# A change to a kernel

A Trainium2 kernel in raw Bass. Each change is traced through the code before it is run; then its result is given, and at the end why.

## The inputs

From the reference program:

~~~python
D_MODEL = 1024
BATCH = 1
SEQ = 256
DEPTH = 2
N_MEM = 256
EPS = 1e-6
NEG_INF = -1e30
HEAD_DIM = 64
ROPE_DIM = HEAD_DIM // 4
ROPE_THETA = 500000.0
A_HEADS = 8
A_WIDTH = A_HEADS * HEAD_DIM
MOBA_BLOCK = 256
MOBA_TOPK = 3
MOBA_QCHUNK = 32
B_GROUPS = 8
B_WIDTH = B_GROUPS * HEAD_DIM
GMLP_CHUNK = 128
GLA_HEADS = 4
GLA_DK = (D_MODEL // 2) // GLA_HEADS
GLA_DV = D_MODEL // GLA_HEADS
GLA_LOWRANK = 16
GLA_TAU = 16.0
GLA_CHUNK = 64
X_HEADS = 4
X_HEAD_DIM = D_MODEL // X_HEADS
D_FF = -(-8 * D_MODEL // (3 * 256)) * 256
EV_IN = 3 * A_WIDTH + 2 * B_WIDTH
OD_IN = 2 * GLA_HEADS * GLA_DK + 2 * GLA_HEADS * GLA_DV
GRID_W = 64
CTX_LEN = 256
N_MIXERS = 3
N_HEADS = 16
N_KV_HEADS = 4
HEAD_DIM_2 = D_MODEL // N_HEADS
Q_PER_KV = N_HEADS // N_KV_HEADS
QKV_DIM = (N_HEADS + 2 * N_KV_HEADS) * HEAD_DIM_2
ATTN_SCALE = HEAD_DIM_2 ** -0.5
ROPE_THETA_2 = 10000.0
BLOCK_Q = 128
WINDOW = 128
NA_WIN_H = 8
NA_WIN_W = 16
N_GROUPS = 4
EXPERTS_PER_GROUP = 8
TOP_K_IN_GROUP = 2
def setup_inputs(seed=0):
    out = dict(first_inputs(seed))
    for name, value in second_inputs(seed + 1).items():
        if name != "x":
            out[name + "_2"] = value
    return out
def setup_inputs(seed=0):
    import zlib
    import numpy as np
    out = dict(_drawn_inputs(seed))
    spreads = {}
    factors = {'norm_mem_q': 6.74,
     'norm_mem_kv': 5.951,
     'ev_q_gain': 8.0,
     'ev_k_gain': 8.0,
     'ev_b_s': 3.166,
     'ev_ln_g': 4.764,
     'ev_ln_b': 8.0,
     'od_b_g': 8.0,
     'od_o_gain': 3.105,
     'xa_q_gain': 5.734,
     'xa_k_gain': 6.839,
     'b_ada_2': 2.804,
     'g_attn_2': 8.0,
     'sink_a_2': 8.0,
     'gq_b_2': 8.0,
     'gk_b_2': 8.0,
     'b_group_2': 21.111,
     'b_router_2': 7.339}
    for name, (base, spread) in spreads.items():
        noise = np.random.default_rng([zlib.crc32(name.encode()), seed]).standard_normal(out[name].shape)
        drawn = base * np.exp(spread * noise) if base else spread * noise
        out[name] = jnp.asarray(drawn.astype(out[name].dtype))
    for name, factor in factors.items():
        out[name] = (out[name] * factor).astype(out[name].dtype)
    return out
~~~

## The kernel

This version passes the check below. Parts that the changes do not touch are left out, as marked.

~~~python
from contextlib import ExitStack
import numpy as np
import concourse.bass as bass
from concourse import mybir
F32 = mybir.dt.float32
F32R = mybir.dt.float32r
I32 = mybir.dt.int32
U32 = mybir.dt.uint32
ALU = mybir.AluOpType
ACT = mybir.ActivationFunctionType
AX = mybir.AxisListType.X
P = 128
D = 1024
KD = D // P
NB = 512
# ... lines 16 to 20 left out
EV_HEADS, HD = 8, 64
GL_HEADS, GL_DK, GL_DV, GL_CHUNK, GL_TAU = 4, 128, 256, 64, 16.0
X_HEADS, X_HD = 4, 256
# ... lines 24 to 27 left out
Q_HEADS, KV_HEADS = 16, 4
# ... lines 29 to 34 left out
C_IDENT, C_TRIL, C_CHUNK, C_SAME, C_BEFORE, C_ONES = (P * i for i in range(6))
# ... lines 36 to 45 left out
C_ALL = C_POW + 20
def shape_constants():
    c = np.zeros((P, C_ALL), np.float32)
    i = np.arange(P)
    row, col = i[:, None], i[None, :]
# ... lines 51 to 66 left out
    inv = (np.float32(10000.0) ** (-np.arange(16, dtype=np.float32) / np.float32(16))).astype(np.float32)
# ... lines 68 to 77 left out
class Tally:
    def __init__(self):
        self.made, self.seen, self.latest = {}, {}, None
    def up(self, sem, by=1):
        self.made[id(sem)] = self.made.get(id(sem), 0) + by
        self.latest = (sem, self.made[id(sem)])
        return sem, by
    def last(self):
        return self.latest
    def count(self, sem):
        return self.seen.get(id(sem), 0)
    def next(self, sem, n=1):
        self.seen[id(sem)] = self.seen.get(id(sem), 0) + n
        return sem, self.seen[id(sem)]
def build_program(nc, I, out, upto="all", dbg=None):
    with ExitStack() as ctx:
        def sb(name, shape, dt=F32):
            return ctx.enter_context(nc.sbuf_tensor("sb_" + name, shape, dt))
        def sem(name):
            return ctx.enter_context(nc.semaphore(name))
        bank = [ctx.enter_context(nc.psum_tensor(f"bank{b}", [P, NB], F32)) for b in range(8)]
        T0, T1, S0, S1 = 4, 5, 6, 7
# ... lines 100 to 103 left out
        with ExitStack() as plain:
            *ring, hb, hT, A = (plain.enter_context(nc.sbuf_tensor("sb_" + n, shapes[n], F32)) for n in shapes)
        rounded = {"sb_" + n: ctx.enter_context(nc.sbuf_tensor(f"sb_{n}_rounded", shapes[n], F32R)) for n in shapes}
        def rnd(ap):
            return bass.AP(rounded[ap.tensor.name], ap.offset, ap.ap)
        def whole(ap):
            return rnd(ap).bitcast(F32)
        xs = sb("xs", [P, 4, D])
        bc = sb("bc", [P, 3, D])
        cst = sb("cst", [P, C_ALL])
        st = sb("st", [P, 256])
# ... lines 115 to 119 left out
        ident = cst[:, C_IDENT:C_IDENT + P]
        hTf = hT[:].rearrange("p a b -> p (a b)")
        DR = {"mod": nc.dram_tensor("scratch_mod", [2, 2, MODW], F32, kind="Internal").ap(),
              "tok": nc.dram_tensor("scratch_tokens", [512, D], F32, kind="Internal").ap(),
              "tab": [nc.dram_tensor(f"scratch_table{l}", [N_EXP * CAP, 1], F32, kind="Internal").ap() for l in range(2)],
              "y": [nc.dram_tensor(f"scratch_y{l}", [1024, D], F32, kind="Internal").ap() for l in range(2)]}
        s = {n: sem(n) for n in (
            "act_back", "act_done", "act_go", "act_step", "ctx_loaded", "dest_ready", "dve_step", "e_ready",
            "es_ready", "fin_ready", "gla_dve", "h_ready", "idx_ready", "in_loaded",
# ... lines 129 to 142 stand in the diff
        moe = [loop_sems(l) for l in range(2)]
        stream = []
        first = {}
        def dense(name, w, rows, cols, widths=None):
            first[name] = len(stream)
            kr = rows // P
            for n in range(cols // NB):
                for k0 in range(0, kr, KD):
                    k1 = min(k0 + KD, kr)
                    src = w[k0 * P:k1 * P, n * NB:(n + 1) * NB].rearrange("(k p) n -> p k n", p=P)
# ... lines 153 to 217 left out
        at_s = hTf[:, 0:1024].rearrange("p (b n) -> p b n", b=2)
        at_e = hTf[:, 1024:2048].rearrange("p (b n) -> p b n", b=2)
# ... lines 220 to 226 left out
        gl_kT = view(9216, GL_HEADS, 2 * P)
        gl_ks = view(10240, 2, 2, NB)
        gl_S = hTf[:, 0:3072].rearrange("p (h n v) -> p h n v", h=GL_HEADS, n=3)
        gl_att = hTf[:, 3072:3584].rearrange("p (b i) -> p b i", b=4)
        gl_o = gl_p[:, :, 0:D]
# ... lines 232 to 237 stand in the diff
        def low(lo, t, k0=0, k1=KD):
            v, off = lo
            return v[:, k0:k1, (off + t) * P:(off + t + 1) * P]
        mx = view(0, 2, D)
        mxT = view(2048, 2, KD, P)
# ... lines 243 to 260 left out
        sink8, sink1 = st[:, 176:192], st[:, 192:208]
# ... lines 262 to 269 left out
        for t in range(2):
            for h in range(EV_HEADS):
                nk = (t + 1) * P
                ev_jobs.append(dict(
                    scores=[(0, nk, [(heads_T(ev_T, h, t, P), heads_T(ev_T, EV_HEADS + h, 0, nk))])], nk=nk,
                    mask=cst[:, C_WIN0 + (1 - t) * P:C_WIN0 + 2 * P], scale=HD ** -0.5, sink=None,
                    values=[ev_p[:, k, 2 * NB + h * HD:2 * NB + (h + 1) * HD] for k in range(t + 1)],
                    out=ev_o[:, t, h * HD:(h + 1) * HD]))
        xa_jobs = []
        for t in range(2):
            for h in range(X_HEADS):
                xa_jobs.append(dict(
                    scores=[(0, 2 * P, [(xa_qT[:, 2 * h + k, t * P:(t + 1) * P], xa_kT[:, 2 * h + k, :]) for k in range(2)])],
                    nk=2 * P, mask=None, scale=X_HD ** -0.5, sink=None,
                    values=[xa_v[:, k, h * X_HD:(h + 1) * X_HD] for k in range(2)],
                    out=xa_o[:, t, h * X_HD:(h + 1) * X_HD]))
        def joint_jobs(l, t):
            jobs = []
            for h in range(Q_HEADS):
                g = h // (Q_HEADS // KV_HEADS)
                rot, plain = j_qT[0:HD, 0, h, :], j_qT[0:HD, 1, h, :]
                parts = [(2 * P, 2 * P, [(plain, heads_T(j_kT, g, 2, 2 * P))])]
                tiles = [2, 3]
                if t < 2:
                    parts.insert(0, (0, 2 * P, [(rot, heads_T(j_kT, g, 0, 2 * P))]))
                    tiles = [0, 1, 2, 3]
                else:
                    parts = [(0, 2 * P, parts[0][2])]
# ... lines 298 to 305 stand in the diff
        def _(sp):
            c = Tally()
            sp.dma_start(xs[:, 0:2, :], I["x"][0].rearrange("(t p) d -> p t d", p=P)).then_inc(s["x_loaded"], 16)
            sp.dma_start(xs[:, 2:4, :], I["mem"][0].rearrange("(t p) d -> p t d", p=P)).then_inc(s["x_loaded"], 16)
            def load(n):
                k, cols, src = stream[n]
                dst = slot_of(n)
                if cols == "gu":
                    dst = ring[n % LAND][:].rearrange("p (k two n) -> p k two n", k=KD, two=2)
                if n >= LAND:
                    sp.wait_ge(s["w_used"], n - LAND + 1)
                if cols == "gu":
                    for half in range(2):
                        sp.dma_start(dst[:, :, half, :], src[:, :, half, :]).then_inc(landed[n % LAND], 16)
                else:
                    for k0, k1 in halves(n):
                        sp.dma_start(dst[:, k0:k1, :], src[:, k0:k1, :]).then_inc(landed[n % LAND], 16)
            def experts(l):
                m = moe[l]
                w3 = I["w_gate_2"][l], I["w_up_2"][l], I["w_down_2"][l]
                def fetch(part, j, e):
                    q = 3 * j + part
                    src = w3[part][e:e + 1, :, :] if isinstance(e, int) else w3[part][bass.ds(e, 1), :, :]
                    src = src.rearrange("o (k p) n -> p (o k) n", p=P)
                    dst = ring[q][:].rearrange("p (k n) -> p k n", k=src.shape[1])
                    sp.dma_start(dst, src).then_inc(m[f"landed{q}"], 16)
# ... lines 332 to 347 left out
                steps = less_2 + 2
                expert_steps(sp, less_2, pair)
                sp.wait_ge(m["pe_y_hi"], steps * 2)
# ... lines 351 to 357 left out
            if on("all"):
                sp.wait_ge(*c.next(s["fin_ready"]))
                sp.dma_start(out[0].rearrange("(t p) d -> p t d", p=P), hb[:, 0:2, :]).then_inc(s["out_done"], 16)
# ... lines 361 to 365 left out
            sp.wait_ge(s["out_done"], 16 if dbg is None else 32)
        @block.tensor
        def _(pe):
            c = Tally()
            busy = {}
            def claim(b):
                if b in busy:
                    pe.wait_ge(*busy[b])
            def publish(ins, b, reader, until=None):
                ins.then_inc(*c.up(full[reader][b]))
                busy[b] = until or c.next(free[reader][b])
# ... lines 377 to 381 left out
            def products(b, n, part, xs_of, lo_of, start, stop, rows=P):
                pe.wait_ge(s["w_lo"], 2 * n + part + 1)
# ... lines 384 to 408 left out
            def hT_settled():
                claim(T0)
                claim(T1)
# ... lines 412 to 424 left out
            pe.wait_ge(*c.next(s["prep_ready"]))
# ... lines 426 to 430 left out
            def attention(jobs):
                n = len(jobs)
                e0 = c.count(s["e_ready"])
                for j in range(n + 2):
                    if j < n:
                        sc = S0 + j % 2
                        claim(sc)
                        for col, width, pairs in jobs[j]["scores"]:
                            for m, (a, b) in enumerate(pairs):
                                ins = pe.matmul(bank[sc][:, col:col + width], a, b, start=m == 0, stop=m == len(pairs) - 1)
                        publish(ins, sc, "d", None if jobs[j]["mask"] is not None else (s["e_ready"], e0 + j + 1))
                    if 1 <= j <= n:
                        i = j - 1
                        pe.wait_ge(*c.next(s["e_ready"]))
                        b = T0 + i % 2
                        claim(b)
                        for k in range(jobs[i]["nk"] // P):
                            ins = pe.transpose(bank[b][:, k * P:(k + 1) * P], at_e[:, i % 2, k * P:(k + 1) * P], ident)
                        publish(ins, b, "ad"[i % 2])
                    if j >= 2:
                        i = j - 2
                        pe.wait_ge(*eT_copied[i])
                        claim(i % 2)
                        v = jobs[i]["values"]
                        for k in range(len(v)):
                            ins = pe.matmul(bank[i % 2][:, 0:v[k].shape[-1]], at_eT[:, i % 2, k, :], v[k],
                                            start=k == 0, stop=k == len(v) - 1)
                        publish(ins, i % 2, "d")
# ... lines 459 to 464 stand in the diff
                    claim(b)
                    for k in range(4):
                        ins = pe.transpose(bank[b][0:HD, k * P:(k + 1) * P], src(4 * g + k), ident)
                    publish(ins, b, "ad"[(g + n_b) % 2])
            def out_tiles(src, tiles):
                for b in (0, 1):
                    claim(b)
                for t in tiles:
                    transpose_tile(src[:, t, :], split=True)
            def even_mixer():
# ... lines 475 to 477 left out
                for t in (1, 0):
                    pe.wait_ge(*c.next(s["prep_ready"]))
                    transpose_heads(lambda h: ev_p[:, t, h * HD:(h + 1) * HD], 16)
                pe.wait_ge(*c.next(s["prep_ready"]))
                transpose_tile(ev_ws.rearrange("p g j -> p (g j)"))
                hT_settled()
                for t in range(2):
                    pe.wait_ge(*c.next(s["prep_ready"]))
# ... lines 486 to 496 left out
            def cross(l):
# ... lines 498 to 501 left out
                for src in (xa_k, xa_q):
                    for t in range(2):
                        pe.wait_ge(*c.next(s["prep_ready"]))
# ... lines 505 to 549 left out
            def linear_attention():
# ... lines 551 to 581 left out
                for t in range(2):
                    pe.wait_ge(*c.next(s["prep_ready"]))
# ... lines 584 to 608 left out
                for t in range(2):
                    pe.wait_ge(*c.next(s["prep_ready"]))
# ... lines 611 to 627 left out
            def joint(l):
# ... lines 629 to 638 left out
                for t in range(4):
                    pe.wait_ge(*c.next(s["prep_ready"]))
                    transpose_heads(lambda h: jq[:, t, D + h * HD:D + (h + 1) * HD], KV_HEADS, nb)
                    nb += 1
                for t in range(4 if l == 0 else 2):
                    if t < 2:
                        pe.wait_ge(*c.next(s["prep_ready"]))
                        transpose_heads(lambda h: hb[:, 0, h * HD:(h + 1) * HD], Q_HEADS)
                    else:
# ... lines 648 to 656 stand in the diff
                if tiles == 4:
                    norm(2, split=False)
                hT_settled()
                pe.wait_ge(*c.next(s["small_l"], 64))
                for t in range(tiles):
                    claim(t)
                    for k in range(KD):
                        ins = pe.matmul(bank[t][:, 0:36], hT[:, k, t * P:(t + 1) * P], mw[:, k, :], start=k == 0, stop=k == KD - 1)
# ... lines 665 to 683 left out
            def experts(l):
# ... lines 685 to 687 left out
                steps = less_2 + 2
                for b in range(8):
                    claim(b)
                def turn_rows(j, e, landed_rows):
                    pe.wait_ge(m[f"rows{j}"], landed_rows * 16)
                    pe.sem_inc(s["pe_passed"], 1)
                    for k in range(KD):
                        ins = pe.transpose(bank[T0 + j][:, k * ROWS:(k + 1) * ROWS], mx[0:ROWS, j, k * P:(k + 1) * P], ident[0:ROWS, 0:ROWS])
                    ins.then_inc(m["pe_xT"], 1)
                def hidden(j, e, part):
                    slot = ring[3 * j + part][:].rearrange("p (k n) -> p k n", k=KD)
                    for h in range(2):
                        pe.wait_ge(m["w_lo"], e * 4 + 2 * part + h + 1)
# ... lines 701 to 705 left out
                    ins.then_inc(m[("pe_gate", "pe_up")[part]], 1)
                def turn_act(j, e):
                    pe.wait_ge(m["acted"], e + 1)
                    pe.sem_inc(s["pe_passed"], 1)
                    for k in range(4):
                        ins = pe.transpose(bank[2 * j][:, k * ROWS:(k + 1) * ROWS], mact[0:ROWS, j, k * P:(k + 1) * P], ident[0:ROWS, 0:ROWS])
                    ins.then_inc(m["pe_aT"], 1)
# ... lines 713 to 738 left out
                pe.wait_ge(m["y_lo"], steps * 2)
                pe.wait_ge(m["y_hi"], steps * 2)
# ... lines 741 to 760 left out
        def _(act):
            c = Tally()
            def take(b):
                act.wait_ge(*c.next(full["a"][b]))
            def release(ins, b):
                ins.then_inc(*c.up(free["a"][b]))
            def copy_out(b, dst, src=None):
                take(b)
                release(act.activation(dst, bank[b][:, :] if src is None else src, ACT.Copy), b)
            def lo_chunks(dst):
                copy_out(T0, dst, bank[T0][:, :].rearrange("p (k n) -> p k n", k=4))
            def flag(sem_):
                act.wait_ge(*c.last())
                act.activation(st[:, 60:61], cst[:, 0:1], ACT.Copy).then_inc(*c.up(sem_))
            def high(b, dst, n=4):
                take(b)
                act.activation(rnd(dst), bank[b][:, 0:n * P].rearrange("p (k n) -> p k n", k=n), ACT.Copy).then_inc(*c.up(s["x_hi"]))
            def turned(cols):
                for t in cols:
                    for half, b in enumerate((T0, T1)):
                        high(b, hT[:, 4 * half:4 * half + 4, t * P:(t + 1) * P])
            def split(n, used=True):
# ... lines 783 to 785 left out
                for k0, k1 in halves(n):
                    act.activation(rnd(high_of(n)[:, k0:k1, :]), slot_of(n)[:, k0:k1, :], ACT.Copy).then_inc(*c.up(s["w_hi"]))
            def ahead(n):
                if n + 1 not in moe_at.values():
                    split(n + 1)
            def norm(cols):
                c.next(s["h_ready"], len(cols))
                turned(cols)
            def attention(jobs):
# ... lines 795 to 817 stand in the diff
                        copy_out(T0, dst(4 * g), bank[T0][0:HD, :].rearrange("p (k n) -> p k n", k=4))
            act.wait_ge(s["in_loaded"], 64)
            act.activation(silu_c, cond, ACT.Silu).then_inc(*c.up(s["act_done"]))
            act.wait_ge(*c.next(s["act_go"]))
            act.wait_ge(*c.last())
            act.activation(rnd(silu_s[:, :, 0:2]), silu_c, ACT.Copy).then_inc(*c.up(s["act_back"]))
            split(0)
            split(1)
            act.wait_ge(*c.next(s["act_go"]))
# ... lines 827 to 889 left out
            def linear_attention():
# ... lines 891 to 902 left out
                for t in range(2):
                    act.wait_ge(*c.next(s["act_go"]))
                    v = hb[:, t, NB:2 * NB]
                    act.activation(v, v, ACT.Exp, scale=-1.0).then_inc(*c.up(s["act_step"]))
                    act.wait_ge(*c.last())
                    act.activation(v, v, ACT.Ln, bias=1.0).then_inc(*c.up(s["act_back"]))
                k = 1.0 / GL_TAU
                for t in range(2):
                    take(S0)
                    act.activation(gl_b[:, t, :], bank[S0][:, :], ACT.Copy).then_inc(*c.up(s["act_back"]))
                    take(T0)
                    release(act.activation(dec[:, t, :, :].rearrange("p h c -> p (h c)"), bank[T0][:, 0:8], ACT.Exp, scale=k), T0)
                    act.wait_ge(*c.next(s["act_go"]))
                    act.wait_ge(*c.last())
                    act.activation(gl_b[:, t, :], bank[S0][:, :], ACT.Exp, scale=-k).then_inc(*c.up(s["act_step"]))
                    release(act.activation(hb[:, t, 0:NB], bank[S0][:, :], ACT.Exp, scale=k), S0)
                    v = hb[:, t, NB:2 * NB]
                    act.activation(v, v, ACT.Exp, scale=k).then_inc(*c.up(s["act_back"]))
# ... lines 921 to 932 left out
            def joint(l):
# ... lines 934 to 942 left out
                else:
                    for i in range(2):
                        ahead(first["qkv1"] + i)
                        copy_out((2 * i) % 4, jq[:, 0, i * NB:(i + 1) * NB])
                    ahead(first["qkv1"] + 2)
                    for t in (0, 2):
                        copy_out(t, jq[:, t, 2 * NB:3 * NB])
                flag(s["proj_act"])
                for t in range(4):
                    heads_out(lambda h: j_kT[0:HD, h:h + 4, t * P:(t + 1) * P], KV_HEADS, t)
                for t in range(4 if l == 0 else 2):
# ... lines 954 to 961 stand in the diff
                for t in range(tiles):
                    act.wait_ge(*c.next(s["h_ready"]))
                    act.dma_start(DR["tok"][t * P:(t + 1) * P, :], hb[:, t % 2, :]).then_inc(s[f"tok_stored{t % 2}"], 16)
                    lo_chunks(hT[:, 0:4, t * P:(t + 1) * P])
                for _ in range(2):
                    act.wait_ge(*c.next(s["act_go"]))
                    n = 4 * tiles if _ == 0 else tiles
                    v = st[:, (32, 48)[_]:(32, 48)[_] + n]
                    act.activation(v, v, ACT.Exp).then_inc(*c.up(s["act_back"]))
            def experts(l):
# ... lines 972 to 977 left out
                steps = less_2 + 2
                def high_w(j, part, landed_w):
                    act.wait_ge(m[f"landed{3 * j + part}"], landed_w * 16)
                    slot = ring[3 * j + part][:].rearrange("p (h k n) -> p h k n", h=2, k=KD // 2)
                    for h in range(2):
                        act.activation(rnd(mwh[2 * part + h]), slot[:, h, :, :], ACT.Copy).then_inc(m["w_hi"], 1)
                def high_x(j, e):
                    act.wait_ge(m["pe_xT"], e + 1)
                    act.activation(rnd(mxT[:, j, :, 0:ROWS]), bank[T0 + j][:, :].rearrange("p (k n) -> p k n", k=KD), ACT.Copy).then_inc(m["x_hi"], 1)
                def y_lo(j, e):
                    act.wait_ge(m["pe_y_lo"], e + 1)
                    since(act, m["my_free"], e - 1)
                    act.activation(my[0:ROWS, j, 0:NB], bank[S0][0:ROWS, :], ACT.Copy).then_inc(m["y_lo"], 1)
                def pair(i, last):
                    for j in range(2):
                        e = i * 2 + j
                        more = not (last and j == 1)
                        act.wait_ge(m["pe_gate"], e + 1)
                        since(act, m["acted"], e - 1)
                        act.activation(msil[0:ROWS, j, :], bank[2 * j][ROWS:P, :], ACT.Copy).then_inc(m["gate_low"], 1)
# ... lines 998 to 1001 left out
                        act.wait_ge(m["pe_up"], e + 1)
                        since(act, m["acted"], e)
                        act.activation(mup[0:ROWS, :], bank[2 * j + 1][ROWS:P, :], ACT.Copy).then_inc(m["up_low"], 1)
# ... lines 1005 to 1034 left out
        def _(dve):
            c = Tally()
            def step(ins):
                ins.then_inc(*c.up(s["dve_step"]))
                dve.wait_ge(*c.last())
            def settle():
                dve.wait_ge(*c.last())
            def take(b):
                dve.wait_ge(*c.next(full["d"][b]))
            def release(ins, b):
                ins.then_inc(*c.up(free["d"][b]))
            def flag(sem_):
                step(dve.tensor_copy(st[:, 61:62], cst[:, 0:1]))
                dve.tensor_copy(st[:, 62:63], cst[:, 0:1]).then_inc(*c.up(sem_))
                settle()
            def copy_out(b, dst, src=None):
                take(b)
                release(dve.tensor_copy(dst, bank[b][:, :] if src is None else src), b)
# ... lines 1053 to 1060 left out
            def low_parts(b, lo_dst, hi_src, n=4):
                dve.wait_ge(*c.next(s["x_hi"]))
                release(dve.tensor_tensor(rnd(lo_dst), bank[b][:, 0:n * P].rearrange("p (k n) -> p k n", k=n), whole(hi_src), ALU.subtract), b)
            def turned(tiles, lo=LO2):
                for t in tiles:
                    for half, b in enumerate((T0, T1)):
                        low_parts(b, low(lo, t, 4 * half, 4 * half + 4), hT[:, 4 * half:4 * half + 4, t * P:(t + 1) * P])
            def split(n):
                for q, (k0, k1) in enumerate(halves(n)):
                    dve.wait_ge(s["w_hi"], 2 * n + q + 1)
                    w = slot_of(n)[:, k0:k1, :]
                    dve.tensor_tensor(rnd(w), w, whole(high_of(n)[:, k0:k1, :]), ALU.subtract).then_inc(*c.up(s["w_lo"]))
# ... lines 1073 to 1075 left out
            def norm(tiles, gain, shift=None, stored=None, lo=LO2):
                settle()
                for i, t in enumerate(tiles):
                    if stored:
                        dve.wait_ge(s[f"tok_stored{i}"], stored)
# ... lines 1081 to 1096 left out
            def group_norm(src, groups, width, gains):
# ... lines 1098 to 1102 left out
                dve.tensor_scalar(st[:, 104:104 + groups], st[:, 104:104 + groups], 1.0 / width, EPS, ALU.mult, ALU.add).then_inc(*c.up(s["stat_ready"]))
# ... lines 1104 to 1109 left out
            def residual(n0, units, gates=None, u0=0):
                for u, (n, t) in enumerate(units):
                    if n0 is not None and t == units[0][1]:
                        ahead(n0 + n)
                    b = (u0 + u) % 4
                    x = xs[:, t, n * NB:(n + 1) * NB]
                    take(b)
                    if gates is None:
                        release(dve.tensor_tensor(x, x, bank[b][:, :], ALU.add), b)
                    else:
                        tmp = hb[:, u % 2, 0:NB]
# ... lines 1121 to 1153 stand in the diff
                    if j >= 2:
                        i = j - 2
# ... lines 1156 to 1161 stand in the diff
                    if (g + n_b) % 2 == 1:
                        copy_out(T1, dst(4 * g), bank[T1][0:HD, :].rearrange("p (k n) -> p k n", k=4))
            def rope_angles():
                dve.wait_ge(s["in_loaded"], 64)
                pos, ang, k = st[:, 96:98], st[:, 32:48], st[:, 48:64]
                step(dve.tensor_copy(pos, posi[:]))
                for t in range(2):
                    step(dve.tensor_scalar(ang[:, 8 * t:8 * t + 8], cst[:, C_FREQ:C_FREQ + 8], pos[:, t:t + 1], None, ALU.mult))
# ... lines 1170 to 1182 left out
                dve.tensor_scalar(st[:, 64:96], st[:, 64:96], 3.1415925, -3.1415925, ALU.min, ALU.max).then_inc(*c.up(s["act_go"]))
# ... lines 1184 to 1205 left out
            def even_mixer():
# ... lines 1207 to 1211 left out
                col = lambda i: ev_p[:, 1, i * NB:(i + 1) * NB]
                def prepare(t):
# ... lines 1214 to 1219 left out
                    for q, (a, b) in enumerate(((x1, cos), (x2, sin), (x2, cos), (x1, sin))):
                        dve.tensor_tensor(w[:, q], a, b, ALU.mult).then_inc(*c.up(s["dve_step"]))
                    settle()
                    step(dve.tensor_tensor(x1, w[:, 0], w[:, 1], ALU.subtract))
                    dve.tensor_tensor(x2, w[:, 2], w[:, 3], ALU.add).then_inc(*c.up(s["prep_ready"]))
# ... lines 1225 to 1239 left out
                dve.tensor_tensor(ev_ws, ev_ws, tril, ALU.mult).then_inc(*c.up(s["prep_ready"]))
# ... lines 1241 to 1257 left out
                    dve.tensor_tensor(vf, vf, bc[:, 1, NB:2 * NB], ALU.add).then_inc(*c.up(s["prep_ready"]))
# ... lines 1259 to 1321 left out
            def linear_attention():
# ... lines 1323 to 1342 left out
                    dve.scalar_tensor_tensor(w(t), z(t), -1.0, z(t), ALU.mult, ALU.max).then_inc(*c.up(s["act_go"]))
# ... lines 1344 to 1353 left out
                    dve.tensor_tensor(w(t), w(t), gl_b[:, t, :], ALU.subtract).then_inc(*c.up(s["act_go"]))
# ... lines 1355 to 1360 left out
                    dve.scalar_tensor_tensor(q, q, GL_DK ** -0.5, z(t), ALU.mult, ALU.mult).then_inc(*c.up(s["prep_ready"]))
                for t in range(2):
                    hi_chunks(gl_kT[:, :, t * P:(t + 1) * P])
                for n in range(9):
                    if n < 8:
# ... lines 1366 to 1376 left out
                        dve.tensor_tensor(gl_att[:, n % 4, :], bank[S0 + n % 2][:, 0:P], cst[:, C_CHUNK:C_CHUNK + P], ALU.mult).then_inc(*c.up(s["gla_dve"]))
# ... lines 1378 to 1381 left out
                for t in range(2):
# ... lines 1383 to 1385 left out
                    dve.tensor_tensor(o, o, gl_p[:, t, 2 * D:3 * D], ALU.mult).then_inc(*c.up(s["prep_ready"]))
# ... lines 1387 to 1389 left out
            def rotate(x, cos, sin, dst, tmp, heads):
# ... lines 1391 to 1393 left out
                dve.tensor_tensor(h3(dst), h3(x), wide(cos), ALU.mult).then_inc(*c.up(s["dve_step"]))
                s4 = sin.rearrange("p (a b i) -> p a b i", a=2, b=2)
                for b in range(2):
                    sw = s4[:, :, b, :].unsqueeze(1).to_broadcast([P, heads, 2, 16])
                    dve.tensor_tensor(h4(tmp)[:, :, :, b, :], h4(x)[:, :, :, 1 - b, :], sw, ALU.mult).then_inc(*c.up(s["dve_step"]))
                settle()
            def joint(l):
# ... lines 1401 to 1423 left out
                for t in range(4):
# ... lines 1425 to 1431 left out
                    if t < 2:
                        rotate(k, cst[:, C_COS + HD * t:C_COS + HD * (t + 1)], cst[:, C_SIN + HD * t:C_SIN + HD * (t + 1)],
                               hbf[:, 0:256], hbf[:, 256:512], KV_HEADS)
                        dve.tensor_tensor(k, hbf[:, 0:256], hbf[:, 256:512], ALU.add).then_inc(*c.up(s["prep_ready"]))
# ... lines 1436 to 1438 left out
                for t in range(4):
                    heads_out(lambda h: j_kT[0:HD, h:h + 4, t * P:(t + 1) * P], KV_HEADS, t)
                for t in range(4 if l == 0 else 2):
                    settle()
                    if t < 2:
                        rotate(jq[:, t, 0:D], cst[:, C_COS + HD * t:C_COS + HD * (t + 1)], cst[:, C_SIN + HD * t:C_SIN + HD * (t + 1)],
                               hb[:, 0, :], hb[:, 1, :], Q_HEADS)
                        dve.tensor_tensor(hb[:, 0, :], hb[:, 0, :], hb[:, 1, :], ALU.add).then_inc(*c.up(s["prep_ready"]))
                        heads_out(lambda h: j_qT[0:HD, 0, h:h + 4, :], Q_HEADS)
                    else:
                        flag(s["prep_ready"])
# ... lines 1450 to 1458 stand in the diff
                residual(first[f"w_o{l}"], [(n, t) for n in range(2) for t in tiles], gates=(2, 0))
            def route(l, tiles):
                norm([0, 1], 0, 1, lo=None)
                if tiles == 4:
                    norm([2, 3], 0, 1, stored=16, lo=None)
                T = tiles
                dve.wait_ge(*c.next(s["small_l"], 64))
                for t in range(T):
                    take(t)
                    release(dve.tensor_tensor(mlog[:, t, :], bank[t][:, 0:36], rb, ALU.add), t)
# ... lines 1469 to 1473 left out
                dve.tensor_tensor(e4, lg, wide(gmax, 4), ALU.subtract).then_inc(*c.up(s["act_go"]))
# ... lines 1475 to 1494 left out
                dve.tensor_tensor(st[:, 48:48 + T], best[:, :, 1], best[:, :, 0], ALU.subtract).then_inc(*c.up(s["act_go"]))
# ... lines 1496 to 1501 left out
                total, e21, p, q = st[:, 0:T], st[:, 48:48 + T], st[:, 4:4 + T], st[:, 8:8 + T]
# ... lines 1503 to 1531 left out
            def experts(l):
                m = moe[l]
                less_2 = steps_less_2(dve)
                steps = less_2 + 2
                def low_w(j, e, part):
                    slot = ring[3 * j + part][:].rearrange("p (h k n) -> p h k n", h=2, k=KD // 2)
                    for h in range(2):
                        dve.wait_ge(m["w_hi"], e * 4 + 2 * part + h + 1)
                        dve.tensor_tensor(rnd(slot[:, h, :, :]), slot[:, h, :, :], whole(mwh[2 * part + h]), ALU.subtract).then_inc(m["w_lo"], 1)
                def low_x(j, e):
                    dve.wait_ge(m["x_hi"], e + 1)
                    dve.tensor_tensor(rnd(mxT[:, j, :, ROWS:P]), bank[T0 + j][:, :].rearrange("p (k n) -> p k n", k=KD),
                                      whole(mxT[:, j, :, 0:ROWS]), ALU.subtract).then_inc(m["x_lo"], 1)
                def turned_act(j, e):
                    dve.wait_ge(m["pe_aT"], e + 1)
# ... lines 1547 to 1584 left out
                dve.wait_ge(*c.next(s["y_loaded"], 16 * tiles))
# ... lines 1586 to 1593 left out
            dve.tensor_scalar(rnd(silu_s), zeros, 0.0, None, ALU.mult).then_inc(*c.up(s["act_go"]))
            settle()
            dve.wait_ge(*c.next(s["act_back"]))
            dve.tensor_tensor(rnd(silu_s[:, :, 32:34]), silu_c, whole(silu_s[:, :, 0:2]), ALU.subtract).then_inc(*c.up(s["prep_ready"]))
# ... lines 1598 to 1627 left out
        def experts(pool, c, step, l):
# ... lines 1629 to 1635 left out
            steps = less_2 + 2
            step(pool.memset(view(0, 2 * D), 0.0))
            def apart():
                pool.sem_inc(s["pool_passed"], 1)
            def column(kind, e):
                return idx[:, kind, e:e + 1] if isinstance(e, int) else idx[:, kind, bass.ds(e, 1)]
            def gather(j, e):
# ... lines 1643 to 1646 left out
                apart()
                pool.indirect_dma_start(out=mx[0:ROWS, j, :], out_offset=None, in_=DR["tok"],
                                        in_offset=bass.IndirectOffsetOnAxis(ap=pick[:, 0, j:j + 1], axis=0),
                                        bounds_check=tiles * P - 1, oob_is_err=False).then_inc(m[f"rows{j}"], 16)
            def store(j, e):
                pool.tensor_copy(pick[:, 1, j:j + 1], column(0, e)).then_inc(m["picked_out"], 1)
                pool.wait_ge(m["picked_out"], e + 1)
                pool.wait_ge(m["y_lo"], e + 1)
                pool.wait_ge(m["y_hi"], e + 1)
# ... lines 1656 to 1674 stand in the diff
        @block.gpsimd
        def _(pool):
            c = Tally()
            def step(ins):
                ins.then_inc(*c.up(s["pool_step"]))
                pool.wait_ge(*c.last())
# ... lines 1681 to 1686 left out
            def norms(n=2):
                for i in range(n):
                    pool.wait_ge(*c.next(s["ms_ready"]))
                    pool.tensor_tensor(st[:, 8 + i:9 + i], st[:, 4 + i:5 + i], cst[:, C_POW:C_POW + 1], ALU.pow).then_inc(*c.up(s["rstd_ready"]))
            def normed(n=2):
                pool.wait_ge(*c.next(s["h_ready"], n))
            def stats(*groups):
                for g in groups:
                    pool.wait_ge(*c.next(s["stat_ready"]))
                    pool.tensor_tensor(st[:, 124:124 + g], st[:, 104:104 + g], cst[:, C_POW:C_POW + g], ALU.pow).then_inc(*c.up(s["stat_rstd"]))
            def mod(l, which, k):
                return dr_mod[l, which, k * D:(k + 1) * D]
            pool.dma_start(cst[:], I["shape_constants"]).then_inc(s["in_loaded"], 16)
# ... lines 1700 to 1736 left out
            if on("xa0"):
                pool.wait_ge(s["ms_ready"], c.count(s["ms_ready"]) + 1)
# ... lines 1739 to 1743 left out
            if on("mix1"):
# ... lines 1745 to 1747 left out
                pool.wait_ge(s["ms_ready"], c.count(s["ms_ready"]) + 1)
# ... lines 1749 to 1754 left out
            if on("xa1"):
                pool.wait_ge(s["ms_ready"], c.count(s["ms_ready"]) + 1)
# ... lines 1757 to 1841 left out
~~~

## The check

Each version is built for the chip and then run in the instruction-level simulator with its race detector on. The run must end, and the outputs must be finite and agree with the reference within bounds. A version can fail by a data race, a semaphore race, a deadlock, NaN or inf, wrong values, a read of memory that it has not written, or a refusal by the build. The simulator fills memory that was never written with NaN and refuses most reads of bytes that still belong to an earlier tile. The race detector takes semaphore waits and drains, with what follows from them, as order. Queue order serves between TensorE's matmuls and transposes, except in the row-tile case below; on another engine it does not order a compute instruction's write after an earlier compute instruction's read, whatever the distance. It also counts as data races, when nothing orders them, two engines on one PSUM bank and 32-partition quadrant, reads included; two matmuls from different row tiles of one tiling mode into one bank and quadrant; and two Pool instructions in which different Q7 cores both read or both write the same 16 partitions, the cores being counted from each operand's start partition. A wait on an engine's compute instruction covers its earlier compute instructions. Most reads of SBUF or PSUM bytes last written under another tensor's name are refused, padding included.

## Change 1, to the kernel above

~~~diff
--- before.py
+++ after.py
@@ -129,14 +129,14 @@
             "marks_ready", "mod_rows", "mod_stored", "ms_ready", "mul_ready", "nmax_ready", "out_done",
             "pool_step", "pool_passed", "pe_passed", "prep_ready", "proj_act", "steps_ready", "rows_loaded", "rstd_ready", "sil_ready",
             "small_l", "small_loaded", "stat_ready", "stat_rstd", "tab_done", "tab_loaded", "w_used", "x_loaded",
-            "y_loaded", "w_hi", "w_lo", "x_hi", "bc0", "bc1", "bc2", "tok_stored0", "tok_stored1",
+            "y_loaded", "w_hi", "w_lo", "x_hi", "p_ready", "bc0", "bc1", "bc2", "tok_stored0", "tok_stored1",
         )}
         landed = [sem(f"landed{i}") for i in range(LAND)]
         readers = [("a", b) for b in (0, 1, 2, 3, T0, T1, S0)] + [("d", b) for b in range(8)]
         full, free = ({r: {b: sem(f"{what}_{r}{b}") for q, b in readers if q == r} for r in "ad"} for what in ("full", "free"))
         def loop_sems(l):
             names = ["landed%d" % q for q in range(SLOTS)] + [
-                "rows0", "rows1", "stored", "pe_gate", "pe_up", "pe_xT", "pe_aT", "pe_y_lo", "pe_y_hi", "w_hi", "w_lo",
+                "rows0", "rows1", "stored0", "stored1", "pe_gate", "pe_up", "pe_xT", "pe_aT", "pe_y_lo", "pe_y_hi", "w_hi", "w_lo",
                 "x_hi", "x_lo", "gate_low", "gate_sum", "silu", "up_low", "up_sum", "acted", "aT", "y_lo", "y_hi",
                 "my_free", "picked_in", "picked_out"]
             return {n: sem(f"moe{l}_{n}") for n in names}
@@ -232,6 +232,9 @@
         jq = view(0, 4, QKV)
         j_kT = view(6144, KV_HEADS, 4 * P)
         j_qT = view(8192, 2, Q_HEADS, P)
+        G = Q_HEADS // KV_HEADS
+        j_pT = [v.rearrange("p (k n) -> p k n", k=4) for v in (hTf[:, 2048:4096], hb[:].rearrange("p a b -> p (a b)"))]
+        j_oT = jq[:, :, 0:D].rearrange("p t (k n) -> p t k n", k=KD)
         LO2 = (hT, 2)
         LO_X = (view(6144, KD, 4 * P), 0)
         LO_J = (view(8192, KD, 4 * P), 0)
@@ -298,8 +301,7 @@
                 jobs.append(dict(
                     scores=parts, nk=P * len(tiles), mask=cst[:, (C_WIN0, C_WIN1)[t]:][:, 0:NB] if l == 0 and t < 2 else None,
                     scale=HD ** -0.5, sink=h if l == 0 else None,
-                    values=[jq[:, k, D + (KV_HEADS + g) * HD:D + (KV_HEADS + g + 1) * HD] for k in tiles],
-                    out=jq[:, t, h * HD:(h + 1) * HD]))
+                    values=[jq[:, k, D + (KV_HEADS + g) * HD:D + (KV_HEADS + g + 1) * HD] for k in tiles]))
             return jobs
         block = ctx.enter_context(nc.Block(no_gpsimd_drain=False))
         @block.sync
@@ -459,6 +461,37 @@
                     if 1 <= j <= n:
                         eT_copied[j - 1] = busy[T0 + (j - 1) % 2]
             eT_copied = {}
+            def group_attention(jobs):
+                n = len(jobs)
+                e0 = c.count(s["e_ready"])
+                c.next(s["e_ready"], n)
+                copied = {}
+                for j in range(n + 3):
+                    if j < n:
+                        sc = S0 + j % 2
+                        claim(sc)
+                        for col, width, pairs in jobs[j]["scores"]:
+                            for a, b in pairs:
+                                ins = pe.matmul(bank[sc][:, col:col + width], a, b, start=True, stop=True)
+                        publish(ins, sc, "d", None if jobs[j]["mask"] is not None else (s["e_ready"], e0 + j + 1))
+                    if 1 <= j <= n:
+                        i = j - 1
+                        pe.wait_ge(*c.next(s["p_ready"]))
+                        b = T0 + i % 2
+                        claim(b)
+                        for k in range(jobs[i]["nk"] // P):
+                            ins = pe.transpose(bank[b][:, k * P:(k + 1) * P], at_e[:, i % 2, k * P:(k + 1) * P], ident)
+                        publish(ins, b, "ad"[i % 2])
+                        copied[i] = busy[b]
+                    if j >= G + 2 and (j - 2) % G == 0:
+                        g = (j - 2) // G - 1
+                        pe.wait_ge(*copied[g * G + G - 2])
+                        pe.wait_ge(*copied[g * G + G - 1])
+                        claim(g % 2)
+                        v = jobs[g * G]["values"]
+                        for k in range(len(v)):
+                            ins = pe.matmul(bank[g % 2][0:HD, :], v[k], j_pT[g % 2][:, k, :], start=k == 0, stop=k == len(v) - 1)
+                        publish(ins, g % 2, "d")
             def transpose_heads(src, heads, n_b=0):
                 for g in range(heads // 4):
                     b = (T0, T1)[(g + n_b) % 2]
@@ -648,9 +681,10 @@
                         pe.wait_ge(*c.next(s["prep_ready"]))
                     transpose_heads(lambda h: jq[:, t, h * HD:(h + 1) * HD], Q_HEADS)
                     hT_settled()
-                    attention(joint_jobs(l, t))
-                out_tiles(jq[:, :, 0:D], range(4 if l == 0 else 2))
-                hT_settled()
+                    group_attention(joint_jobs(l, t))
+                pe.wait_ge(*c.next(s["prep_ready"]))
+                for b in (0, 1):
+                    claim(b)
                 gemm(first[f"w_o{l}"], 2, [0, 1, 2, 3] if l == 0 else [0, 1], lambda i, t: "d", LO_J)
             def route(l, tiles):
                 norm(2, split=False)
@@ -795,23 +829,30 @@
                 n = len(jobs)
                 for j in range(n + 1):
                     if j < n:
-                        job = jobs[j]
-                        nk, sc = job["nk"], S0 + j % 2
-                        act.wait_ge(*c.next(s["nmax_ready"]))
-                        src = at_s[:, j % 2, 0:nk]
-                        if job["mask"] is None:
-                            src = bank[sc][:, 0:nk]
-                        nm = st[:, 16 + j % 4:17 + j % 4]
-                        ins = act.activation(at_e[:, j % 2, 0:nk], src, ACT.Exp, bias=nm, scale=job["scale"],
-                                             accum_out=st[:, 20 + j % 4:21 + j % 4])
-                        ins.then_inc(*c.up(s["e_ready"]))
-                        if job["sink"] is not None:
-                            h = job["sink"]
-                            act.activation(st[:, 24 + j % 4:25 + j % 4], sink1[:, h:h + 1], ACT.Exp, bias=nm).then_inc(*c.up(s["es_ready"]))
+                        exponentials(j, jobs[j])
                     if j >= 1 and (j - 1) % 2 == 0:
                         i = j - 1
                         k = jobs[i]["nk"] // P
                         copy_out(T0, at_eT[:, i % 2, 0:k, :], bank[T0][:, 0:k * P].rearrange("p (k n) -> p k n", k=k))
+            def exponentials(j, job):
+                nk, sc = job["nk"], S0 + j % 2
+                act.wait_ge(*c.next(s["nmax_ready"]))
+                src = bank[sc][:, 0:nk] if job["mask"] is None else at_s[:, j % 2, 0:nk]
+                nm = st[:, 16 + j % 4:17 + j % 4]
+                act.activation(at_e[:, j % 2, 0:nk], src, ACT.Exp, bias=nm, scale=job["scale"],
+                               accum_out=st[:, 20 + j % 4:21 + j % 4]).then_inc(*c.up(s["e_ready"]))
+                if job["sink"] is not None:
+                    h = job["sink"]
+                    act.activation(st[:, 24 + j % 4:25 + j % 4], sink1[:, h:h + 1], ACT.Exp, bias=nm).then_inc(*c.up(s["es_ready"]))
+            def group_attention(jobs):
+                n = len(jobs)
+                for j in range(n + 2):
+                    if j < n:
+                        exponentials(j, jobs[j])
+                    if j >= 2 and j % 2 == 0:
+                        i = j - 2
+                        k, h = jobs[i]["nk"] // P, i % G
+                        copy_out(T0, j_pT[i // G % 2][:, 0:k, h * P:(h + 1) * P], bank[T0][:, 0:k * P].rearrange("p (k n) -> p k n", k=k))
             def heads_out(dst, heads, n_b=0):
                 for g in range(heads // 4):
                     if (g + n_b) % 2 == 0:
@@ -954,8 +995,10 @@
                     if t < 2:
                         heads_out(lambda h: j_qT[0:HD, 0, h:h + 4, :], Q_HEADS)
                     heads_out(lambda h: j_qT[0:HD, 1, h:h + 4, :], Q_HEADS)
-                    attention(joint_jobs(l, t))
-                turned(range(4 if l == 0 else 2))
+                    group_attention(joint_jobs(l, t))
+                for t in range(4 if l == 0 else 2):
+                    act.wait_ge(*c.next(s["act_go"]))
+                    act.activation(rnd(hT[:, :, t * P:(t + 1) * P]), j_oT[:, t], ACT.Copy).then_inc(*c.up(s["x_hi"]))
                 for i in range(2):
                     ahead(first[f"w_o{l}"] + i)
             def route(l, tiles):
@@ -1121,33 +1164,37 @@
                         release(dve.tensor_tensor(tmp, bank[b][:, :], bc[:, gates[t // 2], n * NB:(n + 1) * NB], ALU.mult), b)
                         settle()
                         step(dve.tensor_tensor(x, x, tmp, ALU.add))
+            def row_maximum(j, job):
+                nk, sc, q = job["nk"], S0 + j % 2, j % 4
+                top, nm = st[:, 12 + q:13 + q], st[:, 16 + q:17 + q]
+                take(sc)
+                if job["mask"] is not None:
+                    release(dve.tensor_tensor_reduce(at_s[:, j % 2, 0:nk], bank[sc][:, 0:nk], job["mask"], 1.0, -3.0e38,
+                                                     ALU.add, ALU.max, top), sc)
+                    settle()
+                else:
+                    step(dve.tensor_reduce(top, bank[sc][:, 0:nk], AX, ALU.max))
+                if job["sink"] is not None:
+                    h = job["sink"]
+                    step(dve.tensor_tensor(top, top, sink8[:, h:h + 1], ALU.max))
+                dve.tensor_scalar(nm, top, -job["scale"], None, ALU.mult).then_inc(*c.up(s["nmax_ready"]))
+            def inverse_sum(i, job):
+                q = i % 4
+                total, inv = st[:, 20 + q:21 + q], st[:, 28 + q:29 + q]
+                dve.wait_ge(*c.next(s["e_ready"]))
+                if job["sink"] is not None:
+                    dve.wait_ge(*c.next(s["es_ready"]))
+                    step(dve.tensor_tensor(total, total, st[:, 24 + q:25 + q], ALU.add))
+                step(dve.reciprocal(inv, total))
+                return inv
             def attention(jobs):
                 n = len(jobs)
                 for j in range(n + 2):
                     if j < n:
-                        job = jobs[j]
-                        nk, sc, q = job["nk"], S0 + j % 2, j % 4
-                        top, nm = st[:, 12 + q:13 + q], st[:, 16 + q:17 + q]
-                        take(sc)
-                        if job["mask"] is not None:
-                            release(dve.tensor_tensor_reduce(at_s[:, j % 2, 0:nk], bank[sc][:, 0:nk], job["mask"], 1.0, -3.0e38,
-                                                             ALU.add, ALU.max, top), sc)
-                            settle()
-                        else:
-                            step(dve.tensor_reduce(top, bank[sc][:, 0:nk], AX, ALU.max))
-                        if job["sink"] is not None:
-                            h = job["sink"]
-                            step(dve.tensor_tensor(top, top, sink8[:, h:h + 1], ALU.max))
-                        dve.tensor_scalar(nm, top, -job["scale"], None, ALU.mult).then_inc(*c.up(s["nmax_ready"]))
+                        row_maximum(j, jobs[j])
                     if 1 <= j <= n:
                         i = j - 1
-                        q = i % 4
-                        total, inv = st[:, 20 + q:21 + q], st[:, 28 + q:29 + q]
-                        dve.wait_ge(*c.next(s["e_ready"]))
-                        if jobs[i]["sink"] is not None:
-                            dve.wait_ge(*c.next(s["es_ready"]))
-                            step(dve.tensor_tensor(total, total, st[:, 24 + q:25 + q], ALU.add))
-                        step(dve.reciprocal(inv, total))
+                        inverse_sum(i, jobs[i])
                         if i % 2 == 1:
                             k = jobs[i]["nk"] // P
                             copy_out(T1, at_eT[:, 1, 0:k, :], bank[T1][:, 0:k * P].rearrange("p (k n) -> p k n", k=k))
@@ -1156,6 +1203,30 @@
                         take(i % 2)
                         out_ = jobs[i]["out"]
                         release(dve.tensor_scalar(out_, bank[i % 2][:, 0:out_.shape[-1]], st[:, 28 + i % 4:29 + i % 4], None, ALU.mult), i % 2)
+                settle()
+            def group_attention(jobs, t):
+                n = len(jobs)
+                for j in range(n + 4):
+                    if j < n:
+                        row_maximum(j, jobs[j])
+                    if 1 <= j <= n:
+                        i = j - 1
+                        inv = inverse_sum(i, jobs[i])
+                        e = at_e[:, i % 2, 0:jobs[i]["nk"]]
+                        dve.tensor_scalar(e, e, inv, None, ALU.mult).then_inc(*c.up(s["p_ready"]))
+                    if j >= 3 and j % 2 == 1 and j - 2 < n:
+                        i = j - 2
+                        k, h = jobs[i]["nk"] // P, i % G
+                        copy_out(T1, j_pT[i // G % 2][:, 0:k, h * P:(h + 1) * P], bank[T1][:, 0:k * P].rearrange("p (k n) -> p k n", k=k))
+                    if j >= G + 3 and (j - 3) % G == 0:
+                        g = (j - 3) // G - 1
+                        take(g % 2)
+                        o = bank[g % 2][0:HD, :].rearrange("p (a b n) -> p a b n", a=2, b=2)
+                        for b in range(2):
+                            ins = dve.tensor_copy(j_oT[b * HD:(b + 1) * HD, t, 2 * g:2 * g + 2, :], o[:, :, b, :])
+                            if b == 0:
+                                ins.then_inc(*c.up(s["dve_step"]))
+                        release(ins, g % 2)
                 settle()
             def heads_out(dst, heads, n_b=0):
                 for g in range(heads // 4):
@@ -1450,9 +1521,15 @@
                     heads_out(lambda h: j_qT[0:HD, 1, h:h + 4, :], Q_HEADS)
                     if l == 0 and t == 0:
                         step(dve.tensor_scalar(sink8, sink1, float(HD ** 0.5), None, ALU.mult))
-                    attention(joint_jobs(l, t))
+                    group_attention(joint_jobs(l, t), t)
                 tiles = range(4 if l == 0 else 2)
-                turned(tiles, LO_J)
+                for t in tiles:
+                    dve.tensor_copy(st[:, 61:62], cst[:, 0:1]).then_inc(*c.up(s["act_go"]))
+                for t in tiles:
+                    dve.wait_ge(*c.next(s["x_hi"]))
+                    v = low(LO_J, t)
+                    dve.tensor_tensor(rnd(v), j_oT[:, t], whole(hT[:, :, t * P:(t + 1) * P]), ALU.subtract).then_inc(*c.up(s["dve_step"]))
+                flag(s["prep_ready"])
                 filled(2)
                 if l == 0:
                     filled(0)
@@ -1656,19 +1733,23 @@
                 apart()
                 pool.indirect_dma_start(out=DR["y"][l], out_offset=bass.IndirectOffsetOnAxis(ap=pick[:, 1, j:j + 1], axis=0),
                                         in_=my[0:ROWS, j, :], in_offset=None,
-                                        bounds_check=2 * tiles * P - 1, oob_is_err=False).then_inc(m["stored"], 16)
-                pool.wait_ge(m["stored"], (e + 1) * 16)
-                pool.sem_inc(m["my_free"], 1)
+                                        bounds_check=2 * tiles * P - 1, oob_is_err=False).then_inc(m[f"stored{j}"], 16)
             def pair(i, last):
                 for j in range(2):
                     if not last:
                         gather(j, i * 2 + j + 2)
+                    if not isinstance(i, int):
+                        pool.wait_ge(m[f"stored{j}"], i * 16)
+                        pool.sem_inc(m["my_free"], 1)
                     if not (isinstance(i, int) and j == 0):
                         store(1 - j, i * 2 + j - 1)
             gather(0, 0)
             gather(1, 1)
             expert_steps(pool, less_2, pair)
             store(1, less_2 * 2 + 3)
+            for j in range(2):
+                pool.wait_ge(m[f"stored{j}"], steps * 16)
+            apart()
             y = view(0, 4, 2, D)
             for t in range(tiles):
                 pool.dma_start(y[:, t, :, :], DR["y"][l][2 * t * P:2 * (t + 1) * P, :].rearrange("(p j) d -> p j d", j=2)).then_inc(s["y_loaded"], 16)
~~~

### Trace

1. The diff, hunk by hunk.
- Semaphores: `p_ready` is added; each layer's `stored` becomes `stored0` and `stored1`.
- Views: `j_pT` covers `hTf[:, 2048:4096]` and all of `hb` (2 x 1024), each as [P, 4, 512]. `j_oT` views `jq[:, :, 0:D]` as [P, t, 8, 128].
- `joint_jobs` drops `out`.
- PE gains `group_attention`: banks S0, S1, T0, T1, 0, 1. In `joint`, `out_tiles` and `hT_settled` become a `prep_ready` wait and claims of 0 and 1.
- ACT factors out `exponentials`, gains `group_attention`, and writes high halves of `hT` from `j_oT` after `act_go`.
- DVE factors out `row_maximum` and `inverse_sum`, gains `group_attention`, and ends `joint` with `act_go` copies, subtractions and a flag.
- Pool: the wait on a store moves from `store` into `pair`, per slot, with two waits at the end.

2. Trip counts, n = 16, G = 4. PE transposes job i at trip i+1 and multiplies group g at `j = 4g+6`, so 6, 10, 14, 18; `range(n + 3)` ends at 18. ACT copies even i at trip i+2, the last being i = 14 at 16, inside `range(n + 2)`. DVE copies odd i at trip i+2, the last being i = 15 at 17, and takes group g at 4g+7, the last at 19, inside `range(n + 4)`. Every publish has its take.

3. Can the engines block each other? PE trip 6 needs `copied[2]` (ACT trip 4) and `copied[3]` (DVE trip 5). ACT trip 4 needs `nmax_ready` of job 4, hence scores 4, issued at PE trip 4. DVE trip 5 needs scores 5 and `e_ready` of job 4. All are issued before PE's trip 6. At the tail, PE trip 18 needs i = 14 and i = 15, copied at ACT 16 and DVE 17. No cycle.

4. ACT now copies T0 after `exponentials(j)`, so may exp 2 overwrite `at_e[:, 0]` while transpose 0 still reads it? ACT waits `nmax_ready` for job 2; DVE raised that after `take(sc)` of scores 2; PE issued scores 2 after transpose 0, and a wait on an engine's compute instruction covers its earlier compute instructions. The in-place scaling is covered too, since PE waited `p_ready`. `inv` is ordered by `step(dve.reciprocal(inv, total))`.

5. Is `j_pT` overwritten too early? Group g+2's first copy takes a transpose issued at PE trip 4g+9, after the group g product at 4g+6. `hb` is also the rotation buffer: PE's reads of `hb[:, 0]` precede the transposes taken before it is written. The next t's rotation follows DVE's `take` of group 3. With nk = 256 only `0:k`, k = 2, is written and only two values are read.

6. Layout. The product is [64, 512], one bank, column h*128 + q. Head 2a+b of group g belongs to chunk 2g+a, partitions 64b onward; `j_oT[b * HD:(b + 1) * HD, t, 2 * g:2 * g + 2, :]` from `o[:, :, b, :]` agrees. Moving partitions 0:64 of PSUM to 64:128 is one start per operand taken from dim 0, which the Trainium skill's SBUF page allows. The overwritten q columns of tile t were already turned, before the scores that DVE has taken. K and V lie at D and above.

7. Names and overlays. `j_oT` is written plainly and read plainly. `rnd(hT...)` is written by ACT after DVE took group 3, so PE's reads of `at_e` and `j_pT[0]` are finished. `LO_J` at 8192:12288 overlays `j_qT`, whose last reads are earlier still; `jq` ends at 6144. PE's `prep_ready` follows every subtraction through `flag`.

8. Pool. At `pair(i)`, j, the wait is `stored{j}` >= 16i, covering expert 2(i-1)+j. Trip i = 1, j = 0: expert 0, stored at pair 0, j = 1. Trip i = 1, j = 1: expert 1, stored just before at j = 0. `my_free` then counts 2i+j-1, which equals e-1, what `since(act, m["my_free"], e - 1)` asks. Reuse of `pick[:, 1, j]` is covered: `store(0, 2i)` follows the `stored0` wait of the same pair, and `store(1, 2i-1)` follows the `stored1` wait of the previous pair.

9. Do two scatters to `DR["y"][l]` overlap? In middle trips each wait covers the store just issued. At the end, `store(0, 2*steps-2)` and then `store(1, less_2 * 2 + 3)` have no `stored0` wait between them. Both write the same DRAM tensor through indices. The rows should differ per expert, but the table-building lines are left out. A possible overlap only; the rows written decide it.

10. The new handover at the end of `joint` on DVE:
`for t in tiles: dve.tensor_copy(st[:, 61:62], cst[:, 0:1]).then_inc(*c.up(s["act_go"]))`.
For l = 0 that is four instructions writing the same four bytes per partition, back to back. Is trip 1's write ordered after trip 0's? The increment goes to ACT, and DVE waits for nothing between trips; its next wait is `x_hi`, after the fourth. The check takes waits and drains as order and lets queue order serve between TensorE instructions. The skill's VectorE page adds that the pipeline flush between DVE instructions is a start gap rather than a visibility fence. `flag` writes the same column through `step`, which waits; here that wait is absent.

11. Does anything order those writes indirectly? `group_attention` ends in `settle()`, so trip 0 is ordered after earlier writes. The `x_hi` waits cover all four copies before `flag` writes column 61 again. Between copy 0 and copy 1 the printed code has no semaphore path. The written value is the same, so results do not suffer, yet two writes to one address stay unordered, in both layers.

12. Weighing. The attention rewrite, layout and semaphore counts hold. The four unordered writes to `st[:, 61:62]` occur on every schedule and come before any expert scatter of that layer; the last two scatters are a weaker second place. The remaining doubt is whether the detector counts same-engine write after write on DVE, since the check names only a write after a read. The forecast is a data race on `st[:, 61:62]` at the end of the first `joint`.

Verdict before the run: it fails with a data race (chance of passing: 40 in 100).

### Result

The version failed with a data race.

~~~text
RaceCondition: Single-core race (core 0)
WRITE(sb_st) without proper synchronization with prior op WRITE(sb_st) which is DVE instruction #1402, but this WRITE is only synchronized with DVE instructions through #1401.
Prior Instruction I-13431 : DVE TensorCopy wait:S[free_d1]>=51 out=[dt.float32@sb_st_set+61:[[256, 128], [1, 1]]] in=[dt.float32@sb_cst_set:[[2150, 128], [1, 1]]]  update:S[act_go]++1
Current Instruction I-13432 : DVE TensorCopy out=[dt.float32@sb_st_set+61:[[256, 128], [1, 1]]] in=[dt.float32@sb_cst_set:[[2150, 128], [1, 1]]]  update:S[act_go]++1
~~~

## Why change 1 failed

Another version passed the same check. Against the failing version:

~~~diff
--- before.py
+++ after.py
@@ -996,8 +996,8 @@
                         heads_out(lambda h: j_qT[0:HD, 0, h:h + 4, :], Q_HEADS)
                     heads_out(lambda h: j_qT[0:HD, 1, h:h + 4, :], Q_HEADS)
                     group_attention(joint_jobs(l, t))
+                act.wait_ge(*c.next(s["act_go"]))
                 for t in range(4 if l == 0 else 2):
-                    act.wait_ge(*c.next(s["act_go"]))
                     act.activation(rnd(hT[:, :, t * P:(t + 1) * P]), j_oT[:, t], ACT.Copy).then_inc(*c.up(s["x_hi"]))
                 for i in range(2):
                     ahead(first[f"w_o{l}"] + i)
@@ -1523,8 +1523,7 @@
                         step(dve.tensor_scalar(sink8, sink1, float(HD ** 0.5), None, ALU.mult))
                     group_attention(joint_jobs(l, t), t)
                 tiles = range(4 if l == 0 else 2)
-                for t in tiles:
-                    dve.tensor_copy(st[:, 61:62], cst[:, 0:1]).then_inc(*c.up(s["act_go"]))
+                dve.tensor_copy(st[:, 61:62], cst[:, 0:1]).then_inc(*c.up(s["act_go"]))
                 for t in tiles:
                     dve.wait_ge(*c.next(s["x_hi"]))
                     v = low(LO_J, t)
~~~

The message names two DVE `TensorCopy` instructions, I-13431 and I-13432, both writing `sb_st` column 61 and both incrementing `act_go`. They come from the added loop `for t in tiles: dve.tensor_copy(st[:, 61:62], cst[:, 0:1]).then_inc(*c.up(s["act_go"]))`. The first carries `wait:S[free_d1]>=51`, likely from the `settle()` that ends `group_attention`, so everything up to #1401 is ordered. The second carries no wait, so #1402, the copy just before it, is not covered. The increment goes to `act_go`, and DVE does not wait on that between the trips. The rule, from the check's text and the message, is that issue order on DVE does not order two writes to the same bytes; only a wait or drain does.

The repair issues one copy and one increment, and ACT's `act.wait_ge(*c.next(s["act_go"]))` moves out of its loop to match. No second unordered write remains, so this is a cure. One signal suffices: each extra increment stood for no extra work, since the copies follow the same `settle()`.

On a chip the bytes would be harmless: every copy writes the same `cst[:, 0:1]` value, and no printed line reads column 61. Only the checker objects, by the code; not run on a chip.

The trace in hindsight. The forecast was right, by the right cause. Step 10 decided it, quoting the loop and the missing wait; step 11 shut out an indirect order, and the message agrees: the second copy is synchronized only through #1401. The result settles step 12's doubt: same-engine write after write on DVE does count.

Step 9 rested on left-out table lines. Its two last stores stand unchanged in the passing version, so the check did not object to them.

To carry over. When a signal on VectorE is raised by a dummy write and a change puts it in a loop, check that each trip's write to the scratch bytes waits for the previous one, even where the value is the same and nobody reads it.
